# A change to a kernel

A Trainium2 kernel in raw Bass. Each change is traced through the code before it is run; then its result is given, and at the end why.

## The inputs

From the reference program:

~~~python
D_MODEL = 1024
BATCH = 1
SEQ = 512
DEPTH = 2
CHUNK = 64
D_CONV = D_MODEL // 4
CONV_WIDTH = 31
SB_HEAD_DIM = 64
D_SB = D_MODEL // 2
N_SB_HEADS = D_SB // SB_HEAD_DIM
RET_HEAD_DIM = 64
D_RET = D_MODEL // 4
N_RET_HEADS = D_RET // RET_HEAD_DIM
D_MIX = D_CONV + D_SB + D_RET
D_IN_PROJ = 2 * D_CONV + 3 * D_SB + 4 * D_RET
D_FF = ((8 * D_MODEL // 3 + 127) // 128) * 128
Q_BLOCK = 128
ROPE_BASE = 10000.0
EPS = 1e-6
DEPTH_2 = 1
MLA_WIDTH = D_MODEL // 2
MLA_V_DIM = 64
MLA_HEADS = MLA_WIDTH // MLA_V_DIM
MLA_QK_NOPE = 64
MLA_QK_ROPE = 32
MLA_Q_RANK = D_MODEL // 4
MLA_KV_RANK = D_MODEL // 8
ROPE_THETA = 10000.0
GDN_WIDTH = D_MODEL // 4
GDN_HEAD_DIM = 64
GDN_HEADS = GDN_WIDTH // GDN_HEAD_DIM
GDN_CONV = 4
POOL_WIDTH = D_MODEL - MLA_WIDTH - GDN_WIDTH
POOL_WINDOWS = (2, 4, 8, 16)
POOL_GROUPS = 4
POOL_GROUP_DIM = POOL_WIDTH // POOL_GROUPS
MIX_WIDTH = MLA_WIDTH + GDN_WIDTH + POOL_WIDTH
IN_PROJ_DIM = sum(IN_SIZES)
N_GROUPS = 4
EXPERTS_PER_GROUP = 8
def setup_inputs(seed=0):
    out = dict(first_inputs(seed))
    for name, value in second_inputs(seed + 1).items():
        if name != "x":
            out[name + "_2"] = value
    return out
def setup_inputs(seed=0):
    import zlib
    import numpy as np
    out = dict(_drawn_inputs(seed))
    spreads = {}
    factors = {'ffn1_norm': 2.707,
     'conv_ln_g': 4.112,
     'conv_ln_b': 4.161,
     'ret_norm_g': 4.755,
     'ffn2_norm': 3.888,
     'mla_q_norm_2': 8.0,
     'mla_kv_norm_2': 6.815,
     'gdn_out_norm_2': 17.42,
     'pool_scale_2': 9.701,
     'router_b_group_2': 26.716,
     'router_b_expert_2': 6.724}
    for name, (base, spread) in spreads.items():
        noise = np.random.default_rng([zlib.crc32(name.encode()), seed]).standard_normal(out[name].shape)
        drawn = base * np.exp(spread * noise) if base else spread * noise
        out[name] = __import__('jax').numpy.asarray(drawn.astype(out[name].dtype))
    for name, factor in factors.items():
        out[name] = (out[name] * factor).astype(out[name].dtype)
    return out
~~~

## The kernel

This version passes the check below. Parts that the changes do not touch are left out, as marked.

~~~python
from contextlib import ExitStack
import concourse.bass as bass
import numpy as np
from concourse import mybir
F32 = mybir.dt.float32
F32R = mybir.dt.float32r
U32 = mybir.dt.uint32
ACT = mybir.ActivationFunctionType
ALU = mybir.AluOpType
AXX = mybir.AxisListType.X
P = 128
T = 512
D = 1024
KD = D // P
NT = T // P
DEPTH = 2
FF = 2816
KF = FF // P
CW = 256
SLOT = KD * CW
NSLOT = 3
SUB = SLOT // 2
NSUB = 3
MOE_SLOTS = 6
HID_TILES = 12
HEAD = 64
CHUNK = 64
SB_HEADS = 8
RET_HEADS = 4
CONV_TAPS = 31
PAD = CONV_TAPS - 1
MLA_HEADS = 8
NOPE, ROPE = 64, 32
QK = NOPE + ROPE
GDN_HEADS = 4
GDN_TAPS = 4
POOL_WINDOWS = (2, 4, 8, 16)
POOL_PAD = 16
EXPERTS = 32
NBLOCK = EXPERTS + (2 * T - EXPERTS) // P
GROUPS = 4
PER_GROUP = EXPERTS // GROUPS
ALPHA = 2 ** 0.25
RMS_EPS, LN_EPS = 1e-6, 1e-5
BIG = 1e30
FFN_PARTS = ((0, HID_TILES // 2), (HID_TILES // 2, FF // CW))
def constant_tables():
# ... lines 48 to 85 left out
    t["ln_eps"] = np.full((P, 1), LN_EPS)
    t["one"] = np.ones((P, 1))
    t["expert_id"] = np.tile(np.arange(EXPERTS)[None, :], (P, 1))
    t["before"] = 1.0 * (row < col)
    t["token_id"] = np.repeat(i[:, None] + P * np.arange(NT)[None, :], 2, 1)
    t["slot_id"] = np.tile(i[None, :], (P, 1))
    return {k: np.asarray(v, np.float32) for k, v in t.items()}
def offsets(widths):
    at, out = 0, {}
    for name, w in widths:
        out[name] = (at, at + w)
        at += w
    return out, at
CONSTS = constant_tables()
TABLES = {
    "first": ["swap64", "centre64", "neg_suffix", "neg_ones", "cos64", "sin64"] + [f"decay{i}" for i in range(RET_HEADS)],
    "second": ["swap32", "incl", "strict", "later"] + [f"level{i}" for i in range(6)]
    + ["cos32", "sin32", "inv_count0", "inv_count1"],
    "experts": ["before", "token_id", "slot_id", "expert_id"],
}
TABLES["common"] = [k for k in CONSTS if k not in TABLES["first"] + TABLES["second"] + TABLES["experts"]]
TABLE_AT = {g: offsets([(k, CONSTS[k].shape[1]) for k in names]) for g, names in TABLES.items()}
PARAM_AT, PARAM_W = offsets([
    ("ffn1_norm", DEPTH * KD), ("mix_norm", DEPTH * KD), ("ffn2_norm", DEPTH * KD), ("final_norm", KD),
    ("conv_w", DEPTH * 2 * CONV_TAPS), ("conv_b", DEPTH * 2), ("conv_ln_g", DEPTH * 2),
    ("conv_ln_b", DEPTH * 2), ("ret_norm_g", DEPTH * 2),
    ("c", KD), ("b_mod", 6 * KD), ("q_norm", 2), ("kv_norm", 1), ("gdn_conv", 6 * GDN_TAPS),
    ("gdn_g", 1), ("pool_scale", 2), ("pool_w", 128), ("router_w", KD * (GROUPS + EXPERTS)),
    ("ln1_g", KD), ("ln1_b", KD), ("ln2_g", KD), ("ln2_b", KD)])
ROW_AT, ROW_W = offsets([("dt_bias", GDN_HEADS), ("a_log", GDN_HEADS), ("router_b", GROUPS + EXPERTS)])
SCRATCH = {"h_rows": (T, D), "block_rows": (NBLOCK * P, D)}
class Queue:
    def __init__(self, sem):
        self.sem, self.count, self.steps, self.reached = sem, 0, [], {}
    def wait(self, *marks):
        for sem, value in marks:
            if value > self.reached.get(id(sem), 0):
                self.reached[id(sem)] = value
                self.steps.append(lambda e, s=sem, v=value: e.wait_ge(s, v))
    def do(self, op, *marks):
        self.wait(*marks)
        self.count += 1
        self.steps.append(lambda e: op(e).then_inc(self.sem, 1))
        return self.sem, self.count
    def quiet(self, op, *marks):
        self.wait(*marks)
        self.steps.append(op)
    @property
    def last(self):
        return (self.sem, self.count)
class Buffer:
    def __init__(self, ap):
        self.ap, self.free = ap, ()
    def release(self, *marks):
        self.free = marks
class Rotation:
    def __init__(self, aps):
        self.buffers, self.n = [Buffer(a) for a in aps], 0
    def take(self):
        for _ in self.buffers:
            b = self.buffers[self.n % len(self.buffers)]
            self.n += 1
            if b.free is not None:
                break
        assert b.free is not None, "all taken, before their readers are queued"
        out = Buffer(b.ap)
        out.free, b.free = b.free, None
        out.release = lambda *marks, b=b: setattr_free(b, marks)
        return out
def setattr_free(b, marks):
    b.free = marks
def build(nc, io, stages=None):
    with ExitStack() as ctx:
        def sbuf(name, shape, dt=F32):
            return ctx.enter_context(nc.sbuf_tensor(name, shape, dt))
        def sem(name):
            return ctx.enter_context(nc.semaphore(name))
        x = sbuf("x", [P, KD, T])
        ring = sbuf("ring", [P, NSLOT, SLOT])
        param = sbuf("param", [P, PARAM_W])
        rowp = sbuf("rowp", [1, ROW_W])
        small = sbuf("small", [P, 464])
        tables = {"common": sbuf("common_tables", [P, TABLE_AT["common"][1]])}
        sums = Rotation([sbuf(f"square_sum{i}", [P, POOL_PAD + T])[:, :] for i in range(2)])
        psum = ctx.enter_context(nc.psum_tensor("psum", [P, 8, T], F32))
        V, A, PE, G = (Queue(sem(f"{n}_done")) for n in ("vector", "scalar", "tensor", "gpsimd"))
        S = Queue(sem("sync_unused"))
        slot_full = [sem(f"slot{i}_full") for i in range(NSLOT)]
        s_const, s_param, s_out = sem("common_tables_loaded"), sem("parameters_loaded"), sem("out_stored")
        s_tables = sem("tables_loaded")
        def tile(i, n=1):
            return arena[:, i * T:(i + n) * T]
        def K(name, a=0, b=None):
            group = next(g for g, (at_, _) in TABLE_AT.items() if name in at_)
            lo, hi = TABLE_AT[group][0][name]
            return tables[group][:, lo + a:(hi if b is None else lo + b)]
        def W(name, a=0, b=None):
            lo, hi = PARAM_AT[name]
            return param[:, lo + a:(hi if b is None else lo + b)]
        banks = Rotation([psum[:, i, :] for i in range(8)])
        arena, temps = None, None
        hid_hi = hid_lo = None
        phase, phases = [None], []
        def begin(name, tiles, temp_tiles, group=None, hidden=False):
            nonlocal arena, temps, hid_hi, hid_lo
            fence()
            if phase[0]:
                phase[0].close()
            phase[0] = ExitStack()
            n = len(phases)
            phases.append(name)
            if hidden:
                hid_hi = phase[0].enter_context(nc.sbuf_tensor(f"hidden_hi{n}", [P, HID_TILES, T], F32R))
                hid_lo = phase[0].enter_context(nc.sbuf_tensor(f"hidden_lo{n}", [P, HID_TILES, T], F32R))
            arena = phase[0].enter_context(nc.sbuf_tensor(f"arena{n}", [P, tiles * T], F32))
            temps = Rotation([tile(i) for i in temp_tiles])
            if group:
                tables[group] = phase[0].enter_context(nc.sbuf_tensor(f"tables{n}", [P, TABLE_AT[group][1]], F32))
                dst = tables[group]
                G.steps.append(lambda e: e.dma_start(dst[:, :], io[group]).then_inc(s_tables, 16))
                loaded[0] += 16
        loaded = [0]
        def mm(out, lhsT, rhs, start, stop, *marks, last=False, loose=False):
            def op(e):
                return e.matmul(out, lhsT, rhs, start=start, stop=stop, skip_group_check=loose)
            return PE.do(op, *marks) if last else PE.quiet(op, *marks)
        holds_exp_ln = [False]
        def act(out, in_, func, *marks, scale=1.0, bias=0.0, accum=None):
            if func in (ACT.Exp, ACT.Ln) and not holds_exp_ln[0]:
                A.steps.append(lambda e: e.preload_act_table_set("natural_log_exp_and_others"))
                holds_exp_ln[0] = True
            elif func in (ACT.Silu, ACT.Sigmoid):
                holds_exp_ln[0] = False
            if accum is not None:
                return A.do(lambda e: e.activation(out, in_, func, bias=bias, scale=scale, accum_out=accum), *marks)
            return A.do(lambda e: e.activation(out, in_, func, bias=bias, scale=scale), *marks)
        def tt(out, a, b, op, *marks, q=V):
            return q.do(lambda e: e.tensor_tensor(out, a, b, op), *marks)
        def ts(out, a, s1, s2, op0, op1, *marks, q=V):
            if op1 is None:
                return q.do(lambda e: e.tensor_scalar(out, a, s1, None, op0), *marks)
            return q.do(lambda e: e.tensor_scalar(out, a, s1, s2, op0, op1), *marks)
        def stt(out, a, s, b, op0, op1, *marks):
            return V.do(lambda e: e.scalar_tensor_tensor(out=out, in0=a, scalar=s, in1=b, op0=op0, op1=op1), *marks)
        def copy(out, a, *marks, q=V):
            if q is A:
                return act(out, a, ACT.Copy, *marks)
            return q.do(lambda e: e.tensor_copy(out, a), *marks)
        def fence():
            marks = [q.last for q in (V, A, PE, G) if q.count]
            for q in (V, A, G):
                q.wait(*marks)
        def sbuf_phase(name, shape):
            return phase[0].enter_context(nc.sbuf_tensor(name, shape, F32))
        loads = [0]
        slot_free = [()] * NSLOT
        def load(src, width=SLOT):
            i = loads[0] % NSLOT
            use = loads[0] // NSLOT + 1
            loads[0] += 1
            assert slot_free[i] is not None, "slot filled before its readers are queued"
            S.wait(*slot_free[i])
            slot_free[i] = None
            S.steps.append(lambda e: e.dma_start(ring[:, i, 0:width], src).then_inc(slot_full[i], 16))
            return i, (slot_full[i], 16 * use)
        def done_with(i, *marks):
            slot_free[i] = marks
        split_ctx = ExitStack()
        w_hi = split_ctx.enter_context(nc.sbuf_tensor("w_hi", [P, NSUB, SUB], F32R))
        w_lo = split_ctx.enter_context(nc.sbuf_tensor("w_lo", [P, NSUB, SUB], F32R))
        h_hi = split_ctx.enter_context(nc.sbuf_tensor("h_hi", [P, KD, T], F32R))
        h_lo = split_ctx.enter_context(nc.sbuf_tensor("h_lo", [P, KD, T], F32R))
        sub_bufs = Rotation([(w_hi[:, i, :], w_lo[:, i, :]) for i in range(NSUB)])
        def split(hi, lo, src, *marks, qlo=V):
            m = act(hi, src, ACT.Copy, *marks)
            return m, tt(lo, src, hi.bitcast(F32), ALU.subtract, m, *marks, q=qlo)
        class Weights:
            def __init__(self, items):
                self.items = list(items)[::-1]
                self.slot, self.raws, self.ready = None, [], []
# ... lines 266 to 284 left out
            def take(self):
                if not self.ready:
                    self.fill()
                got = self.ready.pop(0)
                self.fill()
                return got
            def raw(self):
                if not self.raws:
                    self.fill()
                return self.raws.pop(0)
        def three(out, l_hi, l_lo, r_hi, r_lo, first, final, *marks, last=False):
            mm(out, l_hi, r_hi, first, False, *marks)
            mm(out, l_hi, r_lo, False, False)
            return mm(out, l_lo, r_hi, False, final, last=last)
# ... lines 299 to 313 left out
        def inv_root(out, ss, n, eps, *marks):
            m = act(out, ss, ACT.Ln, *marks, scale=1.0 / n, bias=K(eps)[0:out.shape[0]])
            return act(out, out, ACT.Exp, m, scale=-0.5)
        def sigmoid_of(buf, src, *marks):
            return act(buf, src, ACT.Sigmoid, *marks)
        def silu_of(buf, src, *marks):
            return act(buf, src, ACT.Silu, *marks)
        s_pairs = [sem(f"x_pair{i}_loaded") for i in range(KD // 2)]
        for i in range(KD // 2):
            S.steps.append(lambda e, i=i: e.dma_start(x[:, 2 * i:2 * i + 2, :], io["xT"][2 * i * P:(2 * i + 2) * P, :]
                                                      .rearrange("(t p) n -> p t n", p=P)).then_inc(s_pairs[i], 16))
        A.steps.append(lambda e: e.dma_start(param[:, :], io["params"]).then_inc(s_param, 16))
        A.steps.append(lambda e: e.dma_start(tables["common"][:, :], io["common"]).then_inc(s_const, 16))
        A.steps.append(lambda e: e.dma_start(rowp[:, :], io["rows"]).then_inc(s_const, 16))
        for q in (V, A):
            q.wait((s_param, 16))
        class SquareSum:
            def __init__(self, n, stat="ones"):
                self.n, self.k, self.stat = n, 0, stat
                self.acc = temps.take() if n == 1 else sums.take()
                self.sum = self.acc.ap[:, 0:T]
            def add(self, src, *marks):
                self.k += 1
                if self.k == 1:
                    self.mark = act(self.sum, src, ACT.Square, *marks, *self.acc.free)
                    return
                buf = temps.take()
                m = act(buf.ap, src, ACT.Square, *marks, *buf.free)
                self.mark = tt(self.sum, self.sum, buf.ap, ALU.add, m, self.mark, q=G)
                buf.release(self.mark)
            def flush(self):
                assert self.k == self.n
                self.bank = banks.take()
                self.mark = mm(self.bank.ap, K(self.stat), self.sum, True, True, self.mark, *self.bank.free, last=True)
                self.acc.release(self.mark)
        class Normed:
            def __init__(self, gain, at):
                self.gain, self.at, self.stats, self.ready, self.r = gain, at, SquareSum(KD), [], None
            def add(self, d, *marks, h_read=()):
                t = temps.take()
                m = ts(t.ap, x[:, d, :], W(self.gain, self.at + d, self.at + d + 1), None, ALU.mult, None, *marks, *t.free)
                m = split(h_hi[:, d, :], h_lo[:, d, :], t.ap, m, *h_read, qlo=G)
                t.release(*m)
                self.ready.append(m)
            def root(self, dst):
                self.stats.flush()
                self.r, self.r_ready = dst, inv_root(dst, self.stats.bank.ap, D, "rms_eps", self.stats.mark)
                self.stats.bank.release(self.r_ready)
            def scaled(self, out, src, *marks, scale=1.0):
                if scale == 1.0:
                    return tt(out, src, self.r, ALU.mult, self.r_ready, *marks)
                return stt(out, src, scale, self.r, ALU.mult, ALU.mult, self.r_ready, *marks)
# ... lines 366 to 369 left out
        def mod_start():
            m = act(c_act, W("c"), ACT.Exp, scale=-1.0)
            m = ts(c_act, c_act, 1.0, None, ALU.add, None, m)
            m = V.do(lambda e: e.reciprocal(c_act, c_act), m)
            return tt(c_act, c_act, W("c"), ALU.mult, m)
        def mod_step(j, ready):
            i, full = weights.raw()
            acc = mod_acc.take()
            m = ts(acc.ap, ring[:, i, 0:CW], c_act[:, 0:1], None, ALU.mult, None, full, ready, *acc.free)
            for k in range(1, KD):
                m = stt(acc.ap, ring[:, i, k * CW:(k + 1) * CW], c_act[:, k:k + 1], acc.ap, ALU.mult, ALU.add, m)
            done_with(i, m)
            mod_waiting.append((j, acc, m))
        def mod_columns():
            if not mod_waiting:
                return
            b = banks.take()
            for at, (j, acc, m) in enumerate(mod_waiting):
                for n in range(2):
                    mark = mm(b.ap[:, 2 * at + n:2 * at + n + 1], acc.ap[:, n * P:(n + 1) * P], K("one"), True, True, m,
                              *b.free, last=True)
                acc.release(mark)
            j0, n = mod_waiting[0][0], len(mod_waiting)
            m = tt(mod[:, 2 * j0:2 * (j0 + n)], b.ap[:, 0:2 * n], W("b_mod", 2 * j0, 2 * (j0 + n)), ALU.add, mark)
            b.release(m)
# ... lines 395 to 450 left out
        def mixer1(layer, h, r_tile, then):
# ... lines 452 to 455 left out
            def proj_T(take):
                for n, (b, m) in enumerate(product_T(KD, lambda k: h_hi[:, k, :], lambda k: h_lo[:, k, :],
                                                     lambda k: h.ready[k])):
                    take(n, b, m)
            def keep(dst, scale=1.0):
                def take(n, b, m):
                    mk = h.scaled(tile(dst + n), b.ap, m, scale=scale)
                    b.release(mk)
                    ready[dst + n] = mk
                return take
# ... lines 466 to 476 left out
            def conv_gate(n, b, m):
                s = temps.take()
                ms = h.scaled(s.ap, b.ap, m, *s.free)
                b.release(ms)
                ms = sigmoid_of(s.ap, s.ap, ms)
                ab, ma = a_banks[n]
                mv = h.scaled(vpad[:, n, PAD:PAD + T], ab.ap, ma, m_pad)
                ab.release(mv)
                mv = tt(vpad[:, n, PAD:PAD + T], vpad[:, n, PAD:PAD + T], s.ap, ALU.mult, mv, ms)
                s.release(mv)
                ready["v", n] = mv
# ... lines 488 to 509 left out
            for q in (V, PE):
                q.wait((s_tables, loaded[0]))
            def rotate(dst):
                def take(n, b, m):
# ... lines 514 to 533 left out
            def head_rows(i):
                return slice(HEAD * (i % 2), HEAD * (i % 2) + HEAD)
            def before_only(buf, queue_after):
                marks = []
                for kt in order:
                    blk = buf[:, part[kt][0]:part[kt][0] + P]
                    marks.append(G.do(lambda e, blk=blk: e.affine_select(
                        out=blk, in_=blk, compare_op=ALU.is_gt, fill=0.0, base=0, pattern=[[1, P]],
                        channel_multiplier=-1), queue_after))
                return marks[-1]
# ... lines 544 to 563 left out
            def keep_plain(n, b, m):
                t = temps.take()
                mk = h.scaled(t.ap, b.ap, m, *t.free)
                b.release(mk)
                plain_v.append((t, mk))
# ... lines 569 to 598 left out
            def conv_some(n):
                for _ in range(n):
                    next(conv, None)
# ... lines 602 to 618 left out
            def sb_out(i, w, mw):
                rows = head_rows(i)
                o = banks.take()
                for kt in range(NT):
                    off, n = part[kt][0], T - kt * P
                    m = mm(o.ap[rows, kt * P:T], tile(v_sb + kt)[:, i * HEAD:(i + 1) * HEAD], w.ap[:, off:off + n],
                           kt == 0, kt == NT - 1, mw, ready["v_sb", kt], *o.free, last=True)
                w.release(m)
                mo = split(h_hi[rows, 2 + i // 2, :], h_lo[rows, 2 + i // 2, :], o.ap[rows, :], m, projected)
                o.release(*mo)
                ready["y", 2 + i // 2, i % 2] = mo
# ... lines 630 to 651 left out
            def ret_mix(i, s, scored):
                rows = head_rows(i)
                o = banks.take()
                for kt, ms in enumerate(scored):
                    n, c = T - kt * P, part[kt][0]
                    m = mm(o.ap[rows, kt * P:T], arena[:, v_r * T + kt * CW + i * HEAD:v_r * T + kt * CW + (i + 1) * HEAD],
                           s.ap[:, c:c + n], kt == 0, kt == NT - 1, ms, ready["v_r", kt], *o.free, last=True)
                s.release(m)
                y = tile(q_sb + i // 2)
                mo = copy(y[rows, :], o.ap[rows, :], m, PE.last, q=A)
                o.release(mo)
                ready["ret", i] = mo
            def conv_centre():
                mean = banks.take()
                for n in range(2):
                    m = mm(mean.ap, K("ones"), tile(acc + n), n == 0, n == 1, ready["conv", n], *mean.free, last=True)
                for n in range(2):
                    m1 = act(tile(k_sb + n), mean.ap, ACT.Copy, m, scale=-1.0 / 256)
                    m2 = tt(tile(acc + n), tile(acc + n), tile(k_sb + n), ALU.add, m1)
                    ready["conv", n] = m2
                    var.add(tile(acc + n), m2)
                mean.release(m1)
# ... lines 674 to 686 left out
            def ret_centre(n):
                b = banks.take()
                m = mm(b.ap, K("centre64"), tile(q_sb + n), True, True, ready["ret", 2 * n], ready["ret", 2 * n + 1],
                       *b.free, last=True)
                sv = SquareSum(1, "sum64")
                sv.add(b.ap, m)
                return b, sv
# ... lines 694 to 725 left out
        def residual(d, b, m, then):
            mx = tt(x[:, d, :], b.ap, x[:, d, :], ALU.add, m)
            b.release(mx)
            then(d, mx)
        def out_project(y_ready, take):
            for j in range(D // CW):
                for n, (b, m) in enumerate(product_T(KD, lambda k: h_hi[:, k, :], lambda k: h_lo[:, k, :],
                                                     lambda k: y_ready[k])):
                    take(2 * j + n, b, m)
        def mixer2(h_ready):
# ... lines 736 to 738 left out
            PP = POOL_PAD
# ... lines 740 to 747 left out
            def proj(*takes):
                for n, (b, m) in enumerate(product_T(KD, lambda k: h_hi[:, k, :], lambda k: h_lo[:, k, :],
                                                     lambda k: h_ready[k])):
                    takes[n](n, b, m)
            def keep(dst, name, q=A):
                def take(n, b, m):
                    mk = copy(dst(n), b.ap, m, *m_pads, q=q)
                    b.release(mk)
                    ready[name, n] = mk
                return take
# ... lines 758 to 760 left out
            def keep_kr(n, b, m):
                mk = copy(kr.ap[NOPE:P, :], b.ap[NOPE:P, :], m, q=A)
                b.release(mk)
                ready["kr"] = mk
# ... lines 765 to 780 left out
            for q in (V, PE, G):
                q.wait((s_tables, loaded[0]))
            def latent_norm(tiles, names, gain):
                s = SquareSum(len(tiles))
                for t, nm in zip(tiles, names):
                    s.add(tile(t), ready[nm])
                s.flush()
                r = temps.take()
                m = inv_root(r.ap, s.bank.ap, P * len(tiles), "rms_eps", s.mark, *r.free)
                s.bank.release(m)
                for n, t in enumerate(tiles):
                    mk = stt(tile(t), tile(t), W(gain, n, n + 1), r.ap, ALU.mult, ALU.mult, m)
                r.release(mk)
                return mk
            ckv_ready = latent_norm([ckv], [("ckv", 0)], "kv_norm")
            cq_ready = latent_norm([cq, cq + 1], [("cq", 0), ("cq", 1)], "q_norm")
            def rotate(rows_ap, mp, *marks):
                sw = banks.take()
                r = slice(NOPE, QK)
                ms = mm(sw.ap[r, :], K("swap32")[r, NOPE:QK], rows_ap, True, True, mp, *sw.free, last=True)
                s = temps.take()
                m2 = tt(s.ap[r, :], sw.ap[r, :], K("sin32")[r, :], ALU.mult, ms, *s.free)
                sw.release(m2)
                m1 = tt(rows_ap, rows_ap, K("cos32")[r, :], ALU.mult, mp, ms)
                m3 = tt(rows_ap, rows_ap, s.ap[r, :], ALU.add, m1, m2)
                s.release(m3)
                return m3
# ... lines 808 to 859 left out
            def mla_divide(whole, ps, cs, m):
                m = V.do(lambda e: e.reciprocal(rs[:, cs], rs[:, cs]), m)
                return whole, [(p, ts(p, p, rs[:, cs.start + t:cs.start + t + 1], None, ALU.mult, None, m))
                               for t, p in enumerate(ps)]
# ... lines 864 to 880 left out
            def mla_out(hd, f, mf0, mf):
                rows = slice(HEAD * (hd % 2), HEAD * (hd % 2) + HEAD)
                o = banks.take()
                for kt in range(NT):
                    off, n = part[kt][0], T - kt * P
                    m = mm(o.ap[rows, kt * P:T], tile(v_nat + kt)[:, hd * HEAD:(hd + 1) * HEAD], f.ap[:, off:off + n],
                           kt == 0, kt == NT - 1, mf0, mf, ready["v", kt], *o.free, last=True)
                f.release(m)
                mo = split(h_hi[rows, hd // 2, :], h_lo[rows, hd // 2, :], o.ap[rows, :], m, projected)
                o.release(*mo)
                ready["y", hd // 2, hd % 2] = mo
# ... lines 892 to 921 left out
            def qkv_T(n):
                return gpad[:, n, GDN_TAPS - 1:]
# ... lines 924 to 952 left out
            AT, QKT, TT, UU, XX, BT = 0, 4, 12, 16, 32, 36
# ... lines 954 to 997 left out
            def masked(out, src, name, *marks):
                return tt(out.rearrange("p (t n) -> p t n", t=NT), src.rearrange("p (t n) -> p t n", t=NT),
                          K(name).unsqueeze(1).to_broadcast([P, NT, P]), ALU.mult, *marks, q=G)
            def cols(a):
                return small[:, a:a + 16]
# ... lines 1003 to 1032 left out
            def step(which, *numbers):
                for n in numbers:
                    if n in which:
                        next(which[n], None)
# ... lines 1037 to 1082 left out
            def scaled_rows(dst, src, col, *marks):
                v = [a.rearrange("p (c d) -> p c d", d=HEAD) for a in (dst, src)]
                return tt(v[0], v[1], col.unsqueeze(2).to_broadcast([P, NT * GDN_HEADS, HEAD]), ALU.mult, *marks)
            t_ready, u_ready = {}, {}
            for lv in range(6):
# ... lines 1088 to 1099 left out
                for hd in range(GDN_HEADS):
                    B_, X_ = tile(BT + hd), tile(XX + hd)
                    T_, U_ = tile(TT + hd), tile(UU + hd)
# ... lines 1103 to 1170 left out
                def o_of(hd):
                    f, par = hd // 2, hd % 2
                    return obk[par].ap[HEAD * par:HEAD * par + HEAD, f * HEAD:(f + 1) * HEAD]
# ... lines 1174 to 1226 left out
            def __init__(self):
                self.bank, self.todo = banks.take(), []
            def add(self, d, m):
                self.todo.append((d, m))
                if len(self.todo) > 1:
                    self.product()
            def product(self):
                d, m = self.todo.pop(0)
                self.mark = mm(self.bank.ap, K("ones"), x[:, d, :], d == 0, d == KD - 1, m, *self.bank.free, last=True)
# ... lines 1236 to 1258 left out
        def modulate(x_ready, which, plain=None):
            sh, sc = which * 3 * KD, which * 3 * KD + KD
            out = []
            for k in range(KD):
                t = Buffer(plain[:, k, :]) if plain is not None else temps.take()
                m = ts(t.ap, x[:, k, :], mod[:, sc + k:sc + k + 1], mod[:, sh + k:sh + k + 1], ALU.mult, ALU.add,
                       x_ready[k], *t.free)
                if plain is None:
                    m = split(h_hi[:, k, :], h_lo[:, k, :], t.ap, m, PE.last, qlo=G)
                    t.release(*m)
                out.append(m)
            return out
        def gated(d, src, which, m, release=None):
            gt = which * 3 * KD + 2 * KD + d
            s = temps.take()
            m = ts(s.ap, src, mod[:, gt:gt + 1], None, ALU.mult, None, m, *s.free)
            if release:
                release(m)
            m = stt(x[:, d, :], x[:, d, :], ALPHA, s.ap, ALU.mult, ALU.add, m)
            s.release(m)
            return m
        def route(h, h_ready, work):
            def area(at_, n, dt=None):
                a = work[:, at_:at_ + NT * n]
                return (a if dt is None else a.bitcast(dt)).rearrange("p (t n) -> p t n", t=NT)
# ... lines 1284 to 1289 left out
            N = GROUPS + EXPERTS
# ... lines 1291 to 1308 left out
            def top8(src, m):
                for t in range(NT):
                    m = V.do(lambda e, t=t: e.max(top[:, t, :], src[:, t, :]), m)
                for t in range(NT):
                    m = V.do(lambda e, t=t: e.max_index(idx[:, t, :], top[:, t, :], src[:, t, :]), m)
                return m
# ... lines 1315 to 1341 left out
        def moe(h, h_ready):
            def at(first, n):
                return arena[:, first * T:first * T + n]
# ... lines 1345 to 1349 left out
            for t in range(NT):
                for half in range(2):
# ... lines 1352 to 1358 left out
                    if half == 0:
                        m0 = m
                S.wait(m0, m)
                S.steps.append(lambda e, t=t: e.dma_start(io["h_rows"][t * P:(t + 1) * P, :], rows_buf[t]).then_inc(s_rows, 16))
            for q in (V, PE):
                q.wait((s_tables, loaded[0]))
            ids, wts, m_route = next(routing)
            picks = at(8, 2 * NT * EXPERTS)
            both = at(9, NT * EXPERTS)
            prod = at(10, 2 * NT * EXPERTS)
            run, total = at(11, EXPERTS), arena[:, 11 * T + 64:11 * T + 64 + EXPERTS]
            first = arena[:, 11 * T + 128:11 * T + 128 + EXPERTS]
            picks_ = picks.rearrange("p (c n) -> p c n", n=EXPERTS)
            picks4 = picks.rearrange("p (t k n) -> p t k n", t=NT, k=2)
            both_ = both.rearrange("p (t n) -> p t n", n=EXPERTS)
            m = tt(picks_, K("expert_id").unsqueeze(1).to_broadcast([P, 2 * NT, EXPERTS]),
                   ids.unsqueeze(2).to_broadcast([P, 2 * NT, EXPERTS]), ALU.is_equal, m_route)
            m = tt(both_, picks4[:, :, 0, :], picks4[:, :, 1, :], ALU.add, m)
            rank, count = banks.take(), banks.take()
            W_ = NT * EXPERTS
            mc = mm(count.ap[:, 0:W_], K("ones"), both, True, True, m, *count.free, last=True)
            mr = mm(rank.ap[:, 0:W_], K("before"), both, True, True, *rank.free, last=True)
            base = arena[:, 16 * T:16 * T + (NT + 1) * EXPERTS].rearrange("p (t n) -> p t n", n=EXPERTS)
            for t in range(NT):
                c_t = count.ap[:, t * EXPERTS:(t + 1) * EXPERTS]
                if t == 0:
                    m = V.do(lambda e: e.memset(base[:, 0, :], 0.0))
                    m = copy(base[:, 1, :], c_t, mc, m)
                else:
                    m = tt(base[:, t + 1, :], base[:, t, :], c_t, ALU.add, m)
            count.release(m)
            m = ts(total, base[:, NT, :], 0.0, None, ALU.is_gt, None, m)
            for lim in (128.0, 256.0, 384.0):
                m = stt(total, base[:, NT, :], lim, total, ALU.is_gt, ALU.add, m)
            m = V.do(lambda e: e.tensor_tensor_scan(run, K("ones")[:, 0:EXPERTS], total, 0.0, ALU.mult, ALU.add), m)
            m = tt(first, run, total, ALU.subtract, m)
            m_first = ts(first, first, float(P), None, ALU.mult, None, m)
            ends = at(12, NBLOCK * EXPERTS)
            ends_ = ends.rearrange("p (b n) -> p b n", n=EXPERTS)
            for b0 in range(0, NBLOCK, EXPERTS):
                n = min(EXPERTS, NBLOCK - b0)
                if b0:
                    m = ts(total, run, float(b0), None, ALU.subtract, None, m)
                m = tt(ends_[:, b0:b0 + n, :], (total if b0 else run).unsqueeze(1).to_broadcast([P, n, EXPERTS]),
                       K("expert_id")[:, 0:n].unsqueeze(2).to_broadcast([P, n, EXPERTS]), ALU.is_le, m, m_first)
            bexp = small[:, 128:128 + NBLOCK]
            m = V.do(lambda e: e.tensor_reduce(bexp, ends.rearrange("p (b n) -> p b n", n=EXPERTS), AXX, ALU.add), m)
            bexp_u = small[:, 168:168 + NBLOCK].bitcast(U32)
            m_blk = ts(bexp_u, bexp, float(EXPERTS - 1), None, ALU.min, None, m)
            dest, dest_u = small[:, 112:120], small[:, 120:128].bitcast(U32)
            m = tt(both_, rank.ap[:, 0:NT * EXPERTS].rearrange("p (t n) -> p t n", n=EXPERTS),
                   first.unsqueeze(1).to_broadcast([P, NT, EXPERTS]), ALU.add, mr, mc, m_first)
            m = tt(both_, both_, base[:, 0:NT, :], ALU.add, m)
            for k in range(2):
                m1 = tt(prod.rearrange("p (t k n) -> p t k n", t=NT, k=2)[:, :, k, :], picks4[:, :, k, :], both_, ALU.mult, m)
            rank.release(m)
            m = V.do(lambda e: e.tensor_reduce(dest, prod.rearrange("p (c n) -> p c n", n=EXPERTS), AXX, ALU.add), m1)
            m_dest = copy(dest_u, dest, m)
            place = at(26, 4 * 2 * NT).rearrange("p (a c) -> p a c", c=2 * NT)
            place_u = place.bitcast(U32)
            m = V.do(lambda e: e.tensor_scalar(place_u[:, 0, :], dest_u, 7, None, ALU.logical_shift_right), m_dest)
            m = V.do(lambda e: e.tensor_scalar(place_u[:, 1, :], dest_u, P - 1, None, ALU.bitwise_and), m)
            m = copy(place[:, 2:4, :], place_u[:, 0:2, :], m)
            in_slot = at(23, 2 * NT * P)
            in_block = at(25, 2 * NT * NBLOCK)
            s3, b3 = in_slot.rearrange("p (c n) -> p c n", n=P), in_block.rearrange("p (c n) -> p c n", n=NBLOCK)
            def hot(out, n, at_place, *marks):
                return tt(out, K("slot_id")[:, 0:n].unsqueeze(1).to_broadcast([P, 2 * NT, n]),
                          place[:, at_place, :].unsqueeze(2).to_broadcast([P, 2 * NT, n]), ALU.is_equal, *marks)
            m1 = hot(b3, NBLOCK, 2, m)
            m1 = tt(b3, b3, K("token_id").unsqueeze(2).to_broadcast([P, 2 * NT, NBLOCK]), ALU.mult, m1)
            m1 = hot(s3, P, 3, m1)
            b = banks.take()
            for c in range(2 * NT):
                m = mm(b.ap[:, 0:NBLOCK], s3[:, c, :], b3[:, c, :], c == 0, c == 2 * NT - 1, m1, *b.free, last=True)
            tok_u = small[:, 208:208 + NBLOCK].bitcast(U32)
            m_tok = copy(tok_u, b.ap[:, 0:NBLOCK], m)
            b.release(m_tok)
            next(routing)
            NG = 3
            gathered = [at(17 + 2 * i, D) for i in range(NG)]
            s_gather = [sem(f"gathered{i}") for i in range(NG)]
            gather_free = [()] * NG
            turned = Rotation([at(23 + 2 * i, D) for i in range(2)])
            hid = Rotation([at(27, CW), arena[:, 27 * T + CW:28 * T]])
            hid_t = Rotation([at(28, CW), arena[:, 28 * T + CW:29 * T]])
            outs = Rotation([at(29 + 2 * i, D) for i in range(3)])
            s_y = [sem(f"block_rows_stored{i}") for i in range(3)]
            G.wait((s_rows, 16 * NT), m_tok)
            def gather(blk):
                i = blk % NG
                G.wait(*gather_free[i])
                G.steps.append(lambda e: e.indirect_dma_start(
                    out=gathered[i], out_offset=None, in_=io["h_rows"],
                    in_offset=bass.IndirectOffsetOnAxis(ap=tok_u[:, blk:blk + 1], axis=0)).then_inc(s_gather[i], 16))
                return i, (s_gather[i], 16 * (blk // NG + 1))
            def turn(blk, g):
                i, full = g
                x_t = turned.take()
                marks = []
                for half in range(2):
                    b = banks.take()
                    for k in range(4):
                        m = PE.do(lambda e, o=b.ap[:, k * P:(k + 1) * P], s=gathered[i][:, (4 * half + k) * P:(4 * half + k + 1) * P]:
                                  e.transpose(o, s, K("ident")), full, *b.free)
                    mk = copy(x_t.ap[:, half * T:(half + 1) * T], b.ap, m, *x_t.free, q=(A, V)[half])
                    b.release(mk)
                    marks.append(mk)
                gather_free[i] = (m,)
                return x_t, marks
            expert_of = {}
            def expert_load(name, blk, half, marks=()):
                def src(e):
                    if blk not in expert_of:
                        expert_of[blk] = e.value_load(bexp_u[0:1, blk:blk + 1], min_val=0, max_val=EXPERTS - 1)
                    w = io[name][bass.DynSlice(expert_of[blk], 1)]
                    w = w.rearrange("a p c -> (a p) c")
                    return w if half is None else w[:, half * SLOT:(half + 1) * SLOT]
                return load_with(src)
            moe_ring = sbuf_phase("expert_ring", [P, MOE_SLOTS, SLOT])
            moe_full = [sem(f"expert_slot{i}_full") for i in range(MOE_SLOTS)]
            moe_free, n_moe = [()] * MOE_SLOTS, [0]
            def load_with(src):
                i, use = n_moe[0] % MOE_SLOTS, n_moe[0] // MOE_SLOTS + 1
                n_moe[0] += 1
                S.wait(*moe_free[i])
                moe_free[i] = None
                S.steps.append(lambda e: e.dma_start(moe_ring[:, i, :], src(e)).then_inc(moe_full[i], 16))
                return i, (moe_full[i], 16 * use)
            def gate_up(blk, x_t, x_marks):
                b = banks.take()
                for half in range(2):
                    i, full = expert_load("moe_in", blk, half)
                    for k in range(4):
                        m = mm(b.ap, x_t.ap[:, (4 * half + k) * P:(4 * half + k + 1) * P], moe_ring[:, i, k * T:(k + 1) * T],
                               half + k == 0, half == 1 and k == 3, full, x_marks[half], *b.free, last=k == 3)
                    moe_free[i] = (m,)
                x_t.release(m)
                hb = hid.take()
                m = silu_of(hb.ap, b.ap[:, 0:CW], m, *hb.free)
                m = tt(hb.ap, hb.ap, b.ap[:, CW:2 * CW], ALU.mult, m)
                b.release(m)
                return hb, m
            def turn_hidden(hb, m):
                b, ht = banks.take(), hid_t.take()
                for k in range(2):
                    mk = PE.do(lambda e, o=b.ap[:, k * P:(k + 1) * P], s=hb.ap[:, k * P:(k + 1) * P]:
                               e.transpose(o, s, K("ident")), m, *b.free)
                hb.release(mk)
                mk = copy(ht.ap, b.ap[:, 0:CW], mk, *ht.free)
                b.release(mk)
                return ht, mk
            def down(blk, ht, m_ht):
                i, full = expert_load("moe_down", blk, None)
                ob = outs.take()
                marks = []
                for half in range(2):
                    b = banks.take()
                    for k in range(2):
                        m = mm(b.ap, ht.ap[:, k * P:(k + 1) * P], moe_ring[:, i, k * D + half * T:k * D + (half + 1) * T], k == 0,
                               k == 1, full, m_ht, *b.free, last=True)
                    mk = copy(ob.ap[:, half * T:(half + 1) * T], b.ap, m, *ob.free, q=(A, V)[half])
                    b.release(mk)
                    marks.append(mk)
                ht.release(m)
                moe_free[i] = (m,)
                A.wait(*marks)
                A.steps.append(lambda e: e.dma_start(io["block_rows"][blk * P:(blk + 1) * P, :], ob.ap).then_inc(s_y[blk % 3], 16))
                ob.release((s_y[blk % 3], 16 * (blk // 3 + 1)))
            S.wait(*start, m_blk)
            g = [gather(0), gather(1)]
            cur = turn(0, g[0])
            held = None
            for blk in range(NBLOCK):
                if blk + 2 < NBLOCK:
                    g.append(gather(blk + 2))
                hb, m = gate_up(blk, *cur)
                if blk + 1 < NBLOCK:
                    cur = turn(blk + 1, g[blk + 1])
                if held:
                    down(*held)
                held = (blk, *turn_hidden(hb, m))
            down(*held)
            fence()
            G.wait(*[(s_y[i], 16 * len(range(i, NBLOCK, 3))) for i in range(3)])
            pair = [[at(4 * t + 2 * k, D) for k in range(2)] for t in range(NT)]
            s_pair = [[sem(f"pair{t}{k}") for k in range(2)] for t in range(NT)]
            for t in range(NT):
                for k in range(2):
                    c = 2 * t + k
                    G.steps.append(lambda e, t=t, k=k, c=c: e.indirect_dma_start(
                        out=pair[t][k], out_offset=None, in_=io["block_rows"],
                        in_offset=bass.IndirectOffsetOnAxis(ap=dest_u[:, c:c + 1], axis=0)).then_inc(s_pair[t][k], 16))
            bb = [banks.take() for _ in range(KD)]
            for t in range(NT):
                m = ts(pair[t][0], pair[t][0], wts[:, 2 * t:2 * t + 1], None, ALU.mult, None, (s_pair[t][0], 16))
                m = stt(pair[t][0], pair[t][1], wts[:, 2 * t + 1:2 * t + 2], pair[t][0], ALU.mult, ALU.add, m, (s_pair[t][1], 16))
                for d in range(KD):
                    mt = PE.do(lambda e, o=bb[d].ap[:, t * P:(t + 1) * P], s=pair[t][0][:, d * P:(d + 1) * P]:
                               e.transpose(o, s, K("ident")), m, *bb[d].free)
            return bb, mt
        def weight_order():
            for layer in range(DEPTH):
                yield from ffn_weights(io["ffn1_in"][layer], io["ffn1_out"][layer], mod=layer == 0)
                for j in (0, 1, 2, 3, 4, 5, "v0", "v1", 8, 9, 10, 11):
                    if isinstance(j, str):
                        k0 = int(j[1]) * SLOT
                        yield "split", io["mix_v"][layer, :, k0:k0 + SLOT], SLOT
                    else:
                        yield "split", io["mix_w_in"][layer, j], SLOT
                for j in range(D // CW):
                    yield "split", io["mix_w_out"][layer, j], SLOT
                yield from ffn_weights(io["ffn2_in"][layer], io["ffn2_out"][layer])
            for j in range(7):
                yield "split", io["w_in2"][j], SLOT
            yield "raw", io["w_ukv"], MLA_HEADS * P
            yield "raw", io["w_uq"], 2 * MLA_HEADS * QK
            for j in range(D // CW):
                yield "split", io["w_out2"][j], SLOT
        weights = Weights(weight_order())
        def run():
            begin("ffn", 13, range(8), hidden=True)
            mod_acc.buffers = [Buffer(arena[:, 8 * T + i * CW:8 * T + (i + 1) * CW]) for i in range(8)]
            h = Normed("ffn1_norm", 0)
            for d in range(KD):
                h.add(d, (s_pairs[d // 2], 16))
                h.stats.add(x[:, d, :], (s_pairs[d // 2], 16))
            c_ready = mod_start()
            for q in (V, A, PE, G):
                q.wait((s_const, 32))
            for layer in range(DEPTH):
                if layer:
                    begin("ffn", 13, range(8), hidden=True)
                aside = None
                if layer == 0:
                    def aside():
                        if len(mod_waiting) == 4:
                            mod_columns()
                        mod_step(n_steps[0], c_ready)
                        n_steps[0] += 1
                def after_ffn(nxt):
                    def then(d, m, h_read):
                        nxt.add(d, m, h_read=(h_read,))
                        nxt.stats.add(x[:, d, :], m)
                    return then
                nxt = Normed("mix_norm", layer * KD)
                ffn(h, tile(12), after_ffn(nxt), aside)
                h = nxt
                if layer == 0:
# ... lines 1608 to 1618 left out
                for d in range(KD):
                    h.add(d, mixed_[d], h_read=(PE.last,))
                if stage("mix1"):
                    return
# ... lines 1623 to 1633 left out
            stats.flush()
            r = temps.take()
            m = inv_root(r.ap, stats.bank.ap, D, "rms_eps", stats.mark, *r.free)
            stats.bank.release(m)
# ... lines 1638 to 1650 left out
            def take(d, b, m):
                mean.add(d, gated(d, b.ap, 0, m, b.release))
# ... lines 1653 to 1673 left out
        def stage(name):
            seen[name] = seen.get(name, 0) + 1
            return stages == f"{name}.{seen[name]}"
# ... lines 1677 to 1681 left out
        for d in range(0, KD, 2):
            S.wait(*out_ready[d:d + 2], V.last if stages else out_ready[d])
            S.steps.append(lambda e, d=d: e.dma_start(io["outT"][d * P:(d + 2) * P, :].rearrange("(t p) n -> p t n", p=P),
                                                      x[:, d:d + 2, :]).then_inc(s_out, 16))
        S.wait((s_out, 16 * (KD // 2)))
        block = ctx.enter_context(nc.Block())
        @block.sync
        def _(e):
            for s in S.steps:
                s(e)
        @block.scalar
        def _(e):
            for s in A.steps:
                s(e)
        @block.vector
        def _(e):
            for s in V.steps:
                s(e)
        @block.gpsimd
        def _(e):
            for s in G.steps:
                s(e)
        @block.tensor
        def _(e):
            for s in PE.steps:
                s(e)
def column_chunks(w):
    *lead, k, n = w.shape
    w = w.reshape(*lead, k // P, P, n // CW, CW)
    w = np.moveaxis(w, -2, -4)
    return np.ascontiguousarray(np.swapaxes(w, -3, -2)).reshape(*lead, n // CW, P, k // P * CW)
def feature_columns(v):
    v = np.asarray(v)
    return v.reshape(-1, P).T
# ... lines 1716 to 1758 left out
def kernel(**inputs):
    import concourse.bacc as bacc
    from concourse.bass_utils import run_bass_kernel_spmd
    nc = bacc.Bacc("TRN2", target_bir_lowering=False, num_devices=1)
    arrays = pack(inputs)
    io = {k: nc.dram_tensor(k, v.shape, mybir.dt.from_np(v.dtype), kind="ExternalInput").ap() for k, v in arrays.items()}
    for name, shape in SCRATCH.items():
        io[name] = nc.dram_tensor(name, shape, F32, kind="Internal").ap()
    io["outT"] = nc.dram_tensor("outT", (D, T), F32, kind="ExternalOutput").ap()
    build(nc, io)
    r = run_bass_kernel_spmd(nc, [arrays], core_ids=[0])
    return np.ascontiguousarray(np.asarray(r.results[0]["outT"]).T)[None]
~~~

## The check

Each version is built for the chip and then run in the instruction-level simulator with its race detector on. The run must end, and the outputs must be finite and agree with the reference within bounds. A version can fail by a data race, a semaphore race, a deadlock, NaN or inf, wrong values, a read of memory that it has not written, or a refusal by the build. The simulator fills memory that was never written with NaN and refuses most reads of bytes that still belong to an earlier tile.

## Change 1, to the kernel above

~~~diff
--- before.py
+++ after.py
@@ -1405,6 +1405,8 @@
             m = V.do(lambda e: e.tensor_reduce(bexp, ends.rearrange("p (b n) -> p b n", n=EXPERTS), AXX, ALU.add), m)
             bexp_u = small[:, 168:168 + NBLOCK].bitcast(U32)
             m_blk = ts(bexp_u, bexp, float(EXPERTS - 1), None, ALU.min, None, m)
+            used_u = small[0:1, 262:263].bitcast(U32)
+            m_blk = copy(used_u, run[0:1, EXPERTS - 1:EXPERTS], m_blk)
             dest, dest_u = small[:, 112:120], small[:, 120:128].bitcast(U32)
             m = tt(both_, rank.ap[:, 0:NT * EXPERTS].rearrange("p (t n) -> p t n", n=EXPERTS),
                    first.unsqueeze(1).to_broadcast([P, NT, EXPERTS]), ALU.add, mr, mc, m_first)
@@ -1525,22 +1527,51 @@
                 A.wait(*marks)
                 A.steps.append(lambda e: e.dma_start(io["block_rows"][blk * P:(blk + 1) * P, :], ob.ap).then_inc(s_y[blk % 3], 16))
                 ob.release((s_y[blk % 3], 16 * (blk // 3 + 1)))
+            def blocks(b0, b1):
+                g = {b0: gather(b0), b0 + 1: gather(b0 + 1)}
+                cur = turn(b0, g[b0])
+                held = None
+                for blk in range(b0, b1):
+                    if blk + 2 < b1:
+                        g[blk + 2] = gather(blk + 2)
+                    hb, m = gate_up(blk, *cur)
+                    if blk + 1 < b1:
+                        cur = turn(blk + 1, g[blk + 1])
+                    if held:
+                        down(*held)
+                    held = (blk, *turn_hidden(hb, m))
+                down(*held)
+            def stored(b1):
+                return [(s_y[i], 16 * len(range(i, b1, 3))) for i in range(3)]
             S.wait(*start, m_blk)
-            g = [gather(0), gather(1)]
-            cur = turn(0, g[0])
-            held = None
-            for blk in range(NBLOCK):
-                if blk + 2 < NBLOCK:
-                    g.append(gather(blk + 2))
-                hb, m = gate_up(blk, *cur)
-                if blk + 1 < NBLOCK:
-                    cur = turn(blk + 1, g[blk + 1])
-                if held:
-                    down(*held)
-                held = (blk, *turn_hidden(hb, m))
-            down(*held)
-            fence()
-            G.wait(*[(s_y[i], 16 * len(range(i, NBLOCK, 3))) for i in range(3)])
+            blocks(0, EXPERTS)
+            G.wait(*stored(EXPERTS))
+            engines = (V, A, PE, G, S)
+            before = [(len(q.steps), q.count, dict(q.reached)) for q in engines]
+            blocks(EXPERTS, NBLOCK)
+            G.wait(*stored(NBLOCK))
+            joined = sem("blocks_done")
+            for n, (q, (at_, count_, _)) in enumerate(zip(engines, before)):
+                body = q.steps[at_:]
+                del q.steps[at_:]
+                def either(e, q=q, body=body, count_=count_, count=q.count, own=q.sem):
+                    used = e.value_load(used_u, min_val=0, max_val=NBLOCK)
+                    with e.If(used > EXPERTS):
+                        for step_ in body:
+                            step_(e)
+                        if q is not S:
+                            e.wait_ge(own, count)
+                            e.sem_inc(joined, 1)
+                    with e.Else():
+                        if q is not S:
+                            e.wait_ge(own, count_)
+                            e.sem_inc(joined, 1)
+                q.steps.append(either)
+            for q, name in zip(engines, ("vector", "scalar", "tensor", "gpsimd", "sync")):
+                q.sem, q.count, q.reached = sem(f"{name}_done_after_blocks"), 0, {}
+                q.wait((joined, 4))
+            for b in (*banks.buffers, *temps.buffers, *sums.buffers):
+                b.free = ()
             pair = [[at(4 * t + 2 * k, D) for k in range(2)] for t in range(NT)]
             s_pair = [[sem(f"pair{t}{k}") for k in range(2)] for t in range(NT)]
             for t in range(NT):
~~~

### Trace

**Step 1. The hunks.**
- Hunk 1: a one-element view `used_u` at column 262 of `small` (464 columns) and a V copy from `run[0:1, EXPERTS - 1:EXPERTS]`. `m_blk` becomes that copy's mark.
- Hunk 2, first part: the block loop becomes `blocks(b0, b1)`, and `stored(b1)` gives the `s_y` counts. It touches the rotations `turned`, `hid`, `hid_t`, `outs`, `banks`, and the semaphores `s_gather`, `moe_full`, `s_y`.
- Hunk 2, second part: the steps of `blocks(32, 39)` are cut from five queues and put under `e.If(used > EXPERTS)`. New semaphore `joined`. `fence()` is removed.
- Hunk 2, third part: `q.sem, q.count, q.reached` are replaced on all five queues, each queue waits for `(joined, 4)`, and the `free` fields of `banks`, `temps` and `sums` are emptied.

**Step 2. The new word.** `run` is the inclusive scan of blocks per expert, so `run[0, 31]` is the total. 1024 picks over 32 experts give at most 32 + (1024-32)//128 = 39 = `NBLOCK`, inside `max_val=NBLOCK`. The copy converts F32 to U32, waits for the `m_blk` of `bexp_u`, and V writes SBUF from SBUF, which is legal. Printed neighbours in `small` are 168 to 206 (`bexp_u`) and 208 to 246 (`tok_u`), so 262 is clear of those. The columns used by `route` are left out. Which engines read the word before it lands? S waits for `m_blk`. G waits for `m_tok`, a later V count. PE waits for `m1` of `hot`, also later. A waits for V marks in `down`. V waits for its own later marks, for instance `m_dest`. All five are recorded in the intended order.

**Step 3. Does splitting the loop upset the rotations?** First call, b0=0: gathers 0 and 1, then turn 0; trip 0 gathers 2, multiplies, turns 1. Middle trip 15 gathers 17 into slot 2, whose last reader was `turn(14)`. Last trip 31 has no gather and no turn, runs `down(30)`, then `turn_hidden`; after the loop comes `down(31)`. Everything taken is released. Second call: `gather(32)` uses slot 2 and returns the mark 16*(32//3+1) = 176, for which the transposes of `turn(32)` wait; earlier blocks in slot 2 were 2, 5, ..., 29, ten of them, so 32 is the eleventh and 176 fits. `gather(33)` uses slot 0, the twelfth use, 192. Each of the six `moe_free` entries is set right after its readers are queued, so no `None` reaches `S.wait`. This part closes.

**Step 4. Are skipped blocks needed?** If the total is at most 32, every `dest` lies below 32*128 rows, and `G.wait(*stored(EXPERTS))` covers stores of blocks 0 to 31: slot 0 holds 11 blocks (176), slot 1 eleven (176), slot 2 ten (160). If the total exceeds 32, the second G wait was queued before the cut, so it sits in G's body. The pair gathers read only stored rows either way.

**Step 5. The join, as intended.** Four engines each wait for their own count and add 1 to `joined`, and all five wait for 4, so every increment is needed. `either` binds `count=q.count` and `own=q.sem` as defaults, before the replacement, hence the old semaphore and old counts. `count_` is the count before the body. On paper this replaces the removed `fence()` and also holds PE and S back.

**Step 6. Which semaphore do the recorded steps increment?** The queue's method reads:

`self.steps.append(lambda e: op(e).then_inc(self.sem, 1))`

`return self.sem, self.count`

The return value is evaluated while recording. The lambda is not: `self.sem` is looked up when the lambda is called. When is that? `for s in V.steps: s(e)` stands under `@block.vector`, at the end of `build`, after all recording. By contrast `wait` fixes its semaphore: `lambda e, s=sem, v=value: e.wait_ge(s, v)`.

Now the change executes `q.sem, q.count, q.reached = sem(f"{name}_done_after_blocks"), 0, {}` during recording. The replay comes afterwards. So every `do` step of V, A, PE and G, from the first one of the kernel, is emitted with an increment of `*_done_after_blocks`. Nothing increments `vector_done`, `scalar_done`, `tensor_done` or `gpsimd_done` any more.

**Step 7. The waits, with numbers.** Marks taken before the join still name the old semaphores. Follow the kernel's start. `begin` calls `fence()` with all counts 0, so no wait arises. V waits for `s_param` 16, then `Normed.add(0)` does `ts(t.ap, x[:, d, :], ...)`, which waits for `s_pairs[0]` and returns `(vector_done, 1)`. `split` then queues `act(hi, src, ACT.Copy, *marks)` on A with that mark: A emits `wait_ge(vector_done, 1)`. The V instruction increments `vector_done_after_blocks` to 1, and `vector_done` stays at 0. A stands there for ever.

The low half of the split, on G, waits for `scalar_done` 1 and `vector_done` 1, and neither comes. V goes on until a temp is reused or a mark of another engine is needed, then stops. PE needs the split halves and stops too. S stops once its ring slots need readers. No DMA increments the old four semaphores, so nothing can free them.

**Step 8. Is there anything that would keep the old semaphore alive?** Could the body of `either` save it? `own=q.sem` only waits for the old semaphore and never increments it; the increments inside `body` come from the same late lambdas. Could the `Queue` object itself be replaced rather than mutated? No: the assignment sets attributes of the existing objects in `engines = (V, A, PE, G, S)`, the ones the lambdas hold as `self`. Does the late lookup matter in the unchanged kernel? There `sem` is set once in `__init__`, so the late and early values agree, which explains why the pattern was harmless. The mutation breaks it.

**Step 9. Remaining places.** Emptying `banks.buffers` cannot steal a held bank, because `bb` takes all eight immediately after and needs all eight free anyway. Whether a temp is held across this point lies in left-out lines. Six new semaphores are few against the 256 on the core, of which some are reserved. Branches on five sequencers and `e.Else()` depend on the builder; the skill does not say whether those forms exist, so no refusal rests on them. If the build accepts them, execution stops long before reaching them.

**Step 10. Weighing.** The arithmetic of blocks, rows and slots holds. The certain fault is the late binding of `self.sem`: it is independent of data, of the branch taken and of the schedule, and it bites at the first wait of A for V in `Normed.add`. No wrong value or NaN can reach the output, since the output stores wait for marks that never arrive. The forecast is a hang in which A, G and PE wait for `vector_done` and `scalar_done` at zero. The only rival is a refusal of the branch constructs at build time, which nothing printed supports.

Verdict before the run: it deadlocks (chance of passing: 3 in 100).

### Result

The version deadlocked.

~~~text
DeadlockException: Deadlock detected!
simulate(): machine quiescent with 14 timeline(s) still parked — deadlock:
  The program has branches, so an instruction said to be still to come may never run.
  Core 0: PE is stuck at I-10046 (EventSemaphore, just before kernel.py:210): scalar_done (Sem101) is 0 and must be >= 18. Nothing found on this core adds to it.
  Core 0: PL is stuck at I-8789 (EventSemaphore, just before kernel.py:223): scalar_done (Sem101) is 0 and must be >= 1. Nothing found on this co
~~~

## Trying a fix

Steps 6 and 7 found this. PL waits for `scalar_done` >= 1 and PE for >= 18, both at 0 with nothing adding, because `do` reads `self.sem` at replay. The message is cut after PL. The semaphore must be bound while recording, as `wait` does.

~~~diff
--- before.py
+++ after.py
@@ -126,5 +126,5 @@
         self.wait(*marks)
         self.count += 1
-        self.steps.append(lambda e: op(e).then_inc(self.sem, 1))
+        self.steps.append(lambda e, s=self.sem: op(e).then_inc(s, 1))
         return self.sem, self.count
     def quiet(self, op, *marks):
~~~

Every recorded instruction now increments the semaphore that its returned mark names, including those in the branch body. Waits before the join regain their producers, and counts after it restart on new semaphores. The four increments of `joined` cover either branch. What stays open is column 262 of `small`, a temp possibly held across the emptied `free` fields, and how the branches behave once reached, all hidden so far by the early deadlock. A pass is likely. Chance of passing: 80 in 100.

The patched version passed the check.

The run confirms that binding the semaphore at recording cures the fault; nothing is given up, and no other printed deferred step reads `self.sem`. "Every recorded instruction now increments" is too wide: `quiet` steps add nothing and return no mark; only those of `do` add to the queue's own semaphore, while DMA steps add to theirs as before. Column 262 and the held temps rest on left-out lines. The result does not say which branch ran, so the other is unproven. The patched version was not run on a chip.

## Why change 1 failed

The rule that decides the case: a recorded wait and the recorded increment it depends on must name the same semaphore. The rule comes from the replay under `nc.Block()`, which starts after all recording, so a deferred attribute lookup sees the last value assigned.

A chip would hang too: the Trainium skill's hang page names unsatisfiable semaphore waits as a cause, and these waits are in the emitted program whichever branch is taken. That is not run on hardware.

The trace in hindsight. Steps 6 and 7 decided it. Recounted, these hold: slot 2 has ten blocks before 32, so 176; 192 for block 33; stores of 11, 11 and 10 blocks; six new semaphores.

Step 9 left open whether the branch forms build; the message, which speaks of a program with branches, settles that they do here. The use of `small` column 262 by `route`, and temps held across the join, rested on left-out lines. The failing run stopped before either could matter. The patched version keeps both as they are and passed. Step 4's claim about unstored `block_rows` was consistent with that pass, though one set of inputs exercises one side of the branch.

To carry over. When a change reassigns an attribute of a recording object partway through (here a queue's semaphore), check each deferred lambda that reads it: one that looks the attribute up at replay uses the last value, even for steps recorded before the change.
